# A change to a kernel

A Trainium2 kernel in Tile for eight cores. Each change is traced through the code before it is run; then its result is given, and at the end why.

## The inputs

From the reference program:

~~~python
D_MODEL = 1024
BATCH = 1
SEQ = 512
DEPTH = 2
CHUNK = 64
N_META = 16
N_A_LAYERS = DEPTH // 2
N_B_LAYERS = DEPTH - N_A_LAYERS
CONV_W = 3
HEAD_DIM = 64
N_HEADS = D_MODEL // (2 * HEAD_DIM)
ROT_DIM = HEAD_DIM // 4
ROPE_THETA = 500000.0
Q_BLOCK = 128
N_GROUPS = 4
EXPERTS_PER_GROUP = 8
N_EXPERTS = N_GROUPS * EXPERTS_PER_GROUP
TOP_K = 2
D_EXPERT = 512
ROW_BLOCK = 128
EPS = 1e-6
kernel_name = "yoco_shortconv_diffattn_hiermoe"
_drawn_inputs = setup_float32
def setup_float32(seed: int = 0) -> dict:
    key = jax.random.key(0)
    ks = jax.random.split(key, 24)
    d, f, e = D_MODEL, D_EXPERT, N_EXPERTS
    nrm = lambda k, shp, s: jax.random.normal(k, shp, jnp.float32) * s
    gain = lambda k, shp: 1.0 + 0.02 * jax.random.normal(k, shp, jnp.float32)
    return {
        "x": jax.random.normal(ks[0], (BATCH, SEQ, d), jnp.float32),
        "meta_tokens": nrm(ks[1], (N_META, d), 1.0),
        "a_norm": gain(ks[2], (N_A_LAYERS, d)),
        "a_w_in": nrm(ks[3], (N_A_LAYERS, d, 3 * d), d ** -0.5),
        "a_conv": nrm(ks[4], (N_A_LAYERS, CONV_W, d), CONV_W ** -0.5),
        "a_w_out": nrm(ks[5], (N_A_LAYERS, d, d), d ** -0.5),
        "kv_norm": gain(ks[6], (d,)),
        "w_kv": nrm(ks[7], (d, 2 * d), d ** -0.5),
        "b_norm": gain(ks[8], (N_B_LAYERS, d)),
        "b_w_q": nrm(ks[9], (N_B_LAYERS, d, d), d ** -0.5),
        "b_lambda": nrm(ks[10], (N_B_LAYERS, 4, HEAD_DIM), 0.1),
        "b_subln": gain(ks[11], (N_B_LAYERS, 2 * HEAD_DIM)),
        "b_w_out": nrm(ks[12], (N_B_LAYERS, d, d), d ** -0.5),
        "ffn_norm": gain(ks[13], (DEPTH, d)),
        "r_group": nrm(ks[14], (DEPTH, d, N_GROUPS), d ** -0.5),
        "r_group_b": nrm(ks[15], (DEPTH, N_GROUPS), 0.01),
        "r_expert": nrm(ks[16], (DEPTH, d, e), d ** -0.5),
        "r_expert_b": nrm(ks[17], (DEPTH, e), 0.01),
        "e_gate": nrm(ks[18], (DEPTH, e, d, f), d ** -0.5),
        "e_up": nrm(ks[19], (DEPTH, e, d, f), d ** -0.5),
        "e_down": nrm(ks[20], (DEPTH, e, f, d), f ** -0.5),
        "final_norm": gain(ks[21], (d,)),
    }
def setup_float32(seed=0):
    import zlib
    import numpy as np
    out = dict(_drawn_inputs(seed))
    spreads = {}
    factors = {'b_norm': 3.684,
     'b_subln': 4.117,
     'r_group_b': 8.0,
     'r_expert_b': 3.019,
     'final_norm': 2.749}
    for name, (base, spread) in spreads.items():
        noise = np.random.default_rng([zlib.crc32(name.encode()), seed]).standard_normal(out[name].shape)
        drawn = base * np.exp(spread * noise) if base else spread * noise
        out[name] = __import__('jax').numpy.asarray(drawn.astype(out[name].dtype))
    for name, factor in factors.items():
        out[name] = (out[name] * factor).astype(out[name].dtype)
    return out
def setup_inputs():
    return {k: jnp.asarray(v).astype(jnp.bfloat16) for k, v in setup_float32(0).items()}
~~~

## The kernel

This version passes the check below. Parts that the changes do not touch are left out, as marked.

~~~python
import math
import numpy as np
from concourse import mybir
import concourse.bass as bass
C8 = ("core_a", "core_b", "hbm")
BF = mybir.dt.bfloat16
F32 = mybir.dt.float32
FR = mybir.dt.float32r
ACT = mybir.ActivationFunctionType
# ... lines 10 to 15 stand in the diff
CAP = 64
def input_shard_spec():
    return {
# ... lines 19 to 34 left out
def _small_tables():
# ... lines 36 to 39 left out
            rm[64 * m + d, 64 * m + d + 8] = 1.0
    ident = np.eye(128, dtype=np.float32)
    tri = np.triu(np.ones((128, 128), np.float32), 1)
# ... lines 43 to 48 stand in the diff
    mm = T.matmul
    out = outs[0]
    tab_d = nc.inline_tensor(_small_tables(), name="ctab")
    rot_d = nc.inline_tensor(_rot_tables(), name="crot")
    def sync_dep(inst, other, why):
        tc.add_manual_dep(inst.ins, other.ins.name,
# ... lines 55 to 69 left out
    with cp as cp, wp as wp, st as st:
        S.preload_act_table_set("natural_log_exp_and_others")
        oneb = cp.tile([128, 512], BF, name="oneb")
        V.memset(oneb[:], 1.0)
        onef = cp.tile([128, 128], F32, name="onef")
        V.memset(onef[:], 1.0)
        epst = cp.tile([128, 1], F32, name="epst")
        V.memset(epst[:], EPS)
        def warm(ps, n, cols=512):
            for _ in range(n):
                mm(ps[:, 0:cols], oneb[:, 0:128], oneb[:, 0:cols], start=True, stop=True)
# ... lines 81 to 97 stand in the diff
        srcs = [ins["kv_norm"][:], ins["b_norm"][0], ins["ffn_norm"][0], ins["ffn_norm"][1], ins["final_norm"][:]]
# ... lines 99 to 107 stand in the diff
            chain(nc.sync.dma_start(out=wout[:, 2 * i:2 * i + 2, :], in_=wov[:, 2 * i:2 * i + 2, :]))
        wrb = cp.tile([128, 2, 8, 36], BF, name="wrb")
        rb = cp.tile([66, 2, 36], BF, name="rb")
        lamb = cp.tile([128, 4, 64], BF, name="lamb")
        for l in range(2):
            nc.sync.dma_start(out=wrb[:, l, :, 0:4], in_=ins["r_group"][l].rearrange("(k p) g -> p k g", p=128))
            nc.sync.dma_start(out=wrb[:, l, :, 4:36], in_=ins["r_expert"][l].rearrange("(k p) g -> p k g", p=128))
            nc.sync.dma_start(out=rb[:, l, 0:4], in_=ins["r_group_b"][l:l + 1, :].broadcast_to([66, 4]))
            nc.sync.dma_start(out=rb[:, l, 4:36], in_=ins["r_expert_b"][l:l + 1, :].broadcast_to([66, 32]))
        def expert_pieces(l):
            tiles = {}
            def load(e, nm):
                if nm == "e_down":
                    t = wp.tile([128, 4, D], BF, name="wd")
                    src = ins[nm][l, e].rearrange("(k p) f -> p k f", p=128)
                    parts = [(0, 2), (2, 4)]
                else:
                    t = wp.tile([128, 8, 512], BF, name="wg" if nm == "e_gate" else "wu")
                    src = ins[nm][l, e].rearrange("(k p) f -> p k f", p=128)
# ... lines 127 to 144 left out
        ew0, eg0 = expert_pieces(0)
        issue(eg0, 4)
        idf = tab[:, 0:128]
# ... lines 148 to 155 stand in the diff
        h1 = st.tile([128, 8, 66], F32, name="h1")
        h2 = st.tile([128, 8, 64], F32, name="h2")
# ... lines 158 to 207 stand in the diff
            y = pa.tile([128, 528], F32, name="y")
# ... lines 209 to 220 stand in the diff
                V.tensor_tensor(y[:, so:so + n], y[:, so:so + n], R[:, so:so + n], ALU.mult)
                V.tensor_tensor(z[:, so:so + n], ip[(hf, 0)][:, 0:n], y[:, so:so + n], ALU.mult)
                if hf == 0:
                    zm = z[:, 0:16].rearrange("p (a b) -> p a b", b=2)
                    S.copy(zc[:, :, 0, 64:66], zm)
                    V.tensor_tensor(zc[:, :, 1, 64:66], zm, zc[:, :, 0, 64:66], ALU.subtract)
                c0 = 4 * hf
# ... lines 228 to 245 stand in the diff
        P.tensor_copy(rmr[:], tab[:, 128:256])
        iob = cp.tile([128, CAP], BF, name="iob")
        P.tensor_copy(iob[:], tab[:, 384:384 + CAP])
# ... lines 249 to 257 stand in the diff
                    db = 4 * t + dl
                    for r in range(8):
                        for hl in range(2):
                            i = mm(mp[:, 66 * dl:66 * dl + 66], wout[:, r, 128 * db:128 * db + 128], zr[:, r, hl, :],
                                   start=(r == 0 and hl == 0), stop=(r == 7 and hl == 1))
                            if t + dl + r + hl == 0:
                                fence(i)
                V.tensor_tensor(h0[:, 4 * t:4 * t + 4, :], mp[:, 0:264].rearrange("p (a b) -> p a b", b=66),
                                xoT[:, 4 * t:4 * t + 4, :], ALU.add)
# ... lines 267 to 276 left out
        def att_loads():
            kvv = ins["w_kv"].rearrange("(k p) (s c) -> p k s c", p=128, s=2)
            chain(nc.sync.dma_start(out=wqb[:], in_=ins["b_w_q"][0].rearrange("(k p) c -> p k c", p=128)))
            for s in range(2):
                chain(nc.sync.dma_start(out=wkb[:, :, s, :], in_=kvv[:, :, s, bass.ds(pid * 128, 128)]))
            chain(nc.sync.dma_start(out=rot[:], in_=rot_d[:, :]))
            wv = ins["b_w_out"][0].rearrange("(k p) d -> p k d", p=128)
            for i in range(4):
                chain(nc.sync.dma_start(out=wo[:, 2 * i:2 * i + 2, :], in_=wv[:, 2 * i:2 * i + 2, :]))
            nc.sync.dma_start(out=lamb[:], in_=ins["b_lambda"][:, :, :].rearrange("o a b -> o (a b)").broadcast_to([128, 256]).rearrange("p (a b) -> p a b", a=4))
        gq8 = cp.tile([128, 8], F32, name="gq8")
        gsub = cp.tile([128, 1], F32, name="gsub")
# ... lines 289 to 297 left out
        def lam_prep():
            lv = lamb[:].rearrange("p (a b) c -> p a b c", a=2)
            V.tensor_tensor(lpr[:], lv[:, :, 0, :], lv[:, :, 1, :], ALU.mult)
            V.tensor_reduce(lsum[:], lpr[:], AX.X, ALU.add)
            S.activation(lsum[:], lsum[:], ACT.Exp)
            V.tensor_tensor(lam[:], lsum[:, 1:2], lsum[:, 0:1], ALU.subtract)
            V.tensor_scalar(lam[:], lam[:], -LAM_INIT, None, ALU.add)
        def bc_tok(ap, nt, nb=8):
            return ap.unsqueeze(1).broadcast_to([128, nb, nt])
        def bc_g(ap, nt, nb=8):
            return ap.unsqueeze(2).broadcast_to([128, nb, nt])
        def moe(l, hT, nt, g, ew, hout, hook_fence, hook_mid):
            meta = nt == 66
            nq = 5 if meta else 4
            with tc.sbuf_pool(name=f"moe{l}", bufs=1) as mp_:
                pay = mp_.tile([66, D], BF, name="pay")
# ... lines 314 to 321 left out
                with tc.psum_pool(name=f"psC{l}", bufs=1) as pc:
                    hr = mp_.tile([128, 8, nt], FR, name="hr")
                    sq = mp_.tile([128, 8, nt], BF, name="sq")
                    hb = mp_.tile([128, 8, nt], BF, name="hb")
                    lp = pc.tile([128, 512], F32, name="lp")
                    mp = pc.tile([128, 512], F32, name="mp")
                    tp = pc.tile([128, 1024], BF, name="tpp")
                    wps = pc.tile([128, 512], F32, name="wps")
                    for t in range(2):
                        ks = slice(4 * t, 4 * t + 4)
# ... lines 332 to 334 left out
                        for k in range(4 * t, 4 * t + 4):
                            mm(mp[0:nt, 0:1], sq[:, k, :], oneb[:, 0:1], start=k == 0, stop=k == 7)
                        for k in range(4 * t, 4 * t + 4):
                            T.transpose(tp[0:nt, 128 * k:128 * k + 128], hb[:, k, :], idb[:])
                        for k in range(4 * t, 4 * t + 4):
                            mm(lp[0:nt, 0:36], hr[:, k, :], wr[:, l, k, :], start=k == 0, stop=k == 7)
                    rs = mp_.tile([66, 1], F32, name="rs")
                    S.activation(rs[0:nt], mp[0:nt, 0:1], ACT.Ln, bias=epst[0:nt], scale=1.0 / D)
                    S.activation(rs[0:nt], rs[0:nt], ACT.Exp, scale=-0.5)
# ... lines 344 to 351 stand in the diff
                    pen = mp_.tile([66, 4], F32, name="pen")
                    V.tensor_scalar(pen[0:nt], L[0:nt, 0:4], sm[0:nt, 0:1], 0.0, ALU.add, ALU.is_lt)
                    le = mp_.tile([66, 4, 8], F32, name="le")
                    V.scalar_tensor_tensor(le[0:nt], pen[0:nt].unsqueeze(2).broadcast_to([nt, 4, 8]), -1e30,
                                           L[0:nt, 4:36].rearrange("p (a b) -> p a b", b=8), ALU.mult, ALU.add)
                    lef = le[0:nt].rearrange("p a b -> p (a b)")
                    t8 = mp_.tile([66, 8], F32, name="t8")
                    V.max(t8[0:nt], lef)
                    V.tensor_scalar(sm[0:nt, 2:3], t8[0:nt, 0:1], -1.0, None, ALU.mult)
                    ee = mp_.tile([66, 32], F32, name="ee")
                    S.activation(ee[0:nt], lef, ACT.Exp, bias=sm[0:nt, 2:3])
                    es = mp_.tile([66, 32], F32, name="es")
                    V.scalar_tensor_tensor(es[0:nt], lef, t8[0:nt, 1:2], ee[0:nt], ALU.is_ge, ALU.mult, accum_out=sm[0:nt, 3:4])
                    V.tensor_tensor(sm[0:nt, 4:5], sm[0:nt, 3:4], sm[0:nt, 1:2], ALU.mult)
# ... lines 366 to 372 stand in the diff
                    if meta:
                        ix += cc.remote_dma_broadcast_einops(xmeta[:], pay[64:66, :], remote_sem=cc.sems[0], repeat="R p f -> S (R p) f")
                    ig = cc.remote_dma_broadcast_einops(gall[:], gat[0:64, :], remote_sem=cc.sems[1], rearrange="R (q p) (S e) -> S (R p) q e", sizes={"p": 16, "e": 4})
                    if meta:
                        ig += cc.remote_dma_broadcast_einops(gmeta[:], gat[64:66, :], remote_sem=cc.sems[1], rearrange="R p (S e) -> S (R p) e", sizes={"e": 4})
                    cc.wait_inc(cc.sems[0], ix, acquire=[xall[:]] + ([xmeta[:]] if meta else []))
                    cc.wait_inc(cc.sems[1], ig, acquire=[gall[:]] + ([gmeta[:]] if meta else []))
                V.tensor_copy(gx[:, 0:4, :], gall[:])
                if meta:
# ... lines 382 to 388 left out
                gT = mp_.tile([128, 2, 528], BF, name="gT")
                ysb = mp_.tile([128, 2, D], BF, name="ysb")
                part = [mp_.tile([128, 8, 4, nt], BF, name=f"part{i}") for i in range(2)]
                recv = [mp_.tile([128, 8, 4, nt], BF, name=f"recv{i}") for i in range(2)]
                with tc.psum_pool(name=f"psD{l}", bufs=2) as pd, tc.psum_pool(name=f"psE{l}", bufs=2) as pe, tc.psum_pool(name=f"psF{l}", bufs=1) as pf:
# ... lines 394 to 407 left out
                    for db in range(8):
# ... lines 409 to 414 left out
                        dst = xe[:, db].rearrange("p a b -> p (a b)")
# ... lines 416 to 432 left out
                    def gates_t():
                        for q in range(nq):
                            n = 128 if q < 4 else 16
                            tp = pd.tile([128, 512], BF, name="w")
# ... lines 437 to 439 left out
                    def down(pr):
                        yp = [pf.tile([128, 512], F32, name=f"yp{i}") for i in range(2)]
                        for fb in range(4):
                            for hh in range(2):
                                for ei in range(2):
                                    mm(yp[hh][64 * ei:64 * ei + 64, :], hs[2 * pr + ei][:, fb, :],
                                       ew[(2 * pr + ei, "e_down")][:, fb, 512 * hh:512 * hh + 512], start=fb == 0, stop=fb == 3)
                        V.tensor_copy(ysb[:, pr, 0:512], yp[0][:])
                        S.copy(ysb[:, pr, 512:1024], yp[1][:])
                    gate_up(0)
                    gate_up(1)
# ... lines 451 to 485 stand in the diff
                            ins_ = mm(sp[i][:, 0:4 * nt], idb[:], recv[i][:, r].rearrange("p k t -> p (k t)"), start=r == 0, stop=r == 7)
                        if i == 1:
                            fence(ins_)
                        V.tensor_tensor(hout[:, 4 * i:4 * i + 4, 0:nt], sp[i][:, 0:4 * nt].rearrange("p (k t) -> p k t", t=nt), hT[:, 4 * i:4 * i + 4, 0:nt], ALU.add)
# ... lines 490 to 545 stand in the diff
                qp = pi.tile([128, 512], F32, name="qp")
                vp = pi.tile([128, 512], F32, name="vp")
                vpm = pi.tile([128, 512], F32, name="vpm")
                k2 = pi.tile([128, 512], F32, name="k2")
                q2 = pi.tile([128, 512], F32, name="q2")
                def proj(ps, w, psm, k):
                    x_ = xa[k // 4]
                    mm(ps[:].rearrange("p (r t) -> p r t", r=8), w[:, k], x_[:, :, k % 4, 0:64], start=k == 0, stop=k == 7)
# ... lines 554 to 556 left out
                specs = [(kp, wkr[:, :, 0, :], kpm), (qp, wqr, None), (vp, wkr[:, :, 1, :], vpm)]
# ... lines 558 to 560 left out
                for si, sp_ in enumerate(specs):
                    for k in range(4, 8):
                        i = proj(*sp_, k)
                        if si == 0 and k == 4:
                            fence(i)
# ... lines 566 to 598 stand in the diff
                    nk = 128 * (j + 1)
                    n = nk + 16
                    sst = ap.tile([128, 8], F32, name=f"sst{j % 2}")
                    e = [None, None]
                    for m in range(2):
                        b = 64 * m
                        sp = pj.tile([128, 1024], F32, name="sp")
                        qq = qT[b:b + 64, 128 * j:128 * j + 128]
                        mm(sp[:, 0:nk], qq, kT[b:b + 64, 0:nk], start=True, stop=False)
                        mm(sp[:, nk - 64:nk], mrow[:], oneb[0:1, 0:64], start=False, stop=j == 3)
                        mm(sp[:, nk:nk + 16], qq, kT[b:b + 64, 512:528], start=j == 3, stop=True)
                        V.tensor_reduce(sst[:, m:m + 1], sp[:, 0:n], AX.X, ALU.max, negate=True)
                        et = ap.tile([128, 528], BF, name=f"e{m}{j % 2}")
# ... lines 612 to 659 stand in the diff
                    for r in range(8):
                        i = mm(hp[t][:, 64 * dl:64 * dl + 64], wo[:, r, 128 * db:128 * db + 128], orv[:, r, :], start=r == 0, stop=r == 7)
                        if db + r == 0:
                            fence(i)
                    if dl == 3:
                        V.tensor_tensor(h2[:, 4 * t:4 * t + 4], hp[t][:, 0:256].rearrange("p (k t) -> p k t", t=64), h1[:, 4 * t:4 * t + 4, 0:64], ALU.add)
# ... lines 666 to 668 left out
        moe(1, h2, 64, g_f1, ew1, h3, f1, lambda: None)
        with tc.sbuf_pool(name="fin", bufs=1) as fp, tc.psum_pool(name="psM", bufs=1) as pm:
            sq = fp.tile([128, 8, 64], BF, name="fsq")
            hg = fp.tile([128, 8, 64], BF, name="fhg")
            mp = pm.tile([128, 512], F32, name="fms")
            tp = pm.tile([128, 1024], BF, name="ftp")
            rs = fp.tile([64, 1], F32, name="frs")
            for t in range(2):
                ks = slice(4 * t, 4 * t + 4)
# ... lines 678 to 696 stand in the diff
~~~

## The check

Each version is built for the chip and then run in the instruction-level simulator with its race detector on. The run must end, and the outputs must be finite and agree with the reference within bounds. A version can fail by a data race, a semaphore race, a deadlock, NaN or inf, wrong values, a read of memory that it has not written, or a refusal by the build. The simulator fills memory that was never written with NaN and refuses most reads of bytes that still belong to an earlier tile. Tile gives a tile its slot at its first write; tiles of one tag take their slots in the order in which the code first writes them, while other ready work may be reordered; a deadlock over slots is found when the kernel is built.

## Change 1, to the kernel above

~~~diff
--- before.py
+++ after.py
@@ -10,6 +10,7 @@
 ALU = mybir.AluOpType
 AX = mybir.AxisListType
 G8 = [list(range(8))]
+ENG = mybir.EngineType
 EPS = 1e-6
 LAM_INIT = 0.8 - 0.6 * math.exp(-0.3)
 D = 1024
@@ -43,6 +44,9 @@
     iota = np.broadcast_to(np.arange(1, CAP + 1, dtype=np.float32), (128, CAP))
     return np.ascontiguousarray(np.concatenate([ident, rm, tri, iota], axis=1))
 def kernel(tc, ins, outs):
+    with tc.manual_schedule(engines={ENG.PE, ENG.Activation, ENG.DVE, ENG.Pool}):
+        _kernel(tc, ins, outs)
+def _kernel(tc, ins, outs):
     nc = tc.nc
     V, S, P, T = nc.vector, nc.scalar, nc.gpsimd, nc.tensor
     pid = nc.sync.partition_id()
@@ -81,17 +85,20 @@
         pa_cm = tc.sbuf_pool(name="pa", bufs=1)
         pa = pa_cm.__enter__()
         xt = pa.tile([128, 5, D], BF, name="xt")
-        V.memset(xt[:, 4, :], 0.0)
         tab = cp.tile([128, 384 + CAP], F32, name="tab")
+        va = pa.tile([8, 128], BF, name="va")
         vecs = pa.tile([64, 128], BF, name="vecs")
-        V.memset(vecs[:], 0.0)
         win = pa.tile([128, 8, 3, 128], BF, name="win")
+        xo = pa.tile([66, D], BF, name="xo")
         wv_in = ins["a_w_in"][0].rearrange("(k p) (s c) -> p k s c", p=128, s=3)
+        P.memset(vecs[:], 0.0)
         S.dma_start(out=tab[:], in_=tab_d[:, :])
-        nc.sync.dma_start(out=xt[:, 0:2, :], in_=ins["x"][0, 0:256].rearrange("(q p) d -> p q d", p=128))
+        nc.sync.dma_start(out=xo[0:64, :], in_=ins["x"][0, bass.ds(pid * 64, 64), :])
+        S.dma_start(out=xt[:, 0:2, :], in_=ins["x"][0, 0:256].rearrange("(q p) d -> p q d", p=128))
+        nc.sync.dma_start(out=xo[64:66, :], in_=ins["meta_tokens"][bass.ds(pid * 2, 2), :])
+        S.dma_start(out=va[:], in_=ins["a_norm"][0].rearrange("(k p) -> k p", p=128))
+        nc.sync.dma_start(out=xt[:, 2:4, :], in_=ins["x"][0, 256:512].rearrange("(q p) d -> p q d", p=128))
         S.dma_start(out=xt[0:16, 4, :], in_=ins["meta_tokens"][:, :])
-        nc.sync.dma_start(out=xt[:, 2:4, :], in_=ins["x"][0, 256:512].rearrange("(q p) d -> p q d", p=128))
-        S.dma_start(out=vecs[0:8, :], in_=ins["a_norm"][0].rearrange("(k p) -> k p", p=128))
         for s in (2, 1, 0):
             nc.sync.dma_start(out=win[:, :, s, :], in_=wv_in[:, :, s, bass.ds(pid * 128, 128)])
         nc.sync.dma_start(out=vecs[48:51, :], in_=ins["a_conv"][0][:, bass.ds(pid * 128, 128)])
@@ -99,9 +106,6 @@
         for i, sv in enumerate(srcs):
             P.dma_start(out=vecs[8 * i + 8:8 * i + 16, :], in_=sv.rearrange("(k p) -> k p", p=128))
         P.dma_start(out=vecs[51:52, :], in_=ins["b_subln"][0:1, :])
-        xo = pa.tile([66, D], BF, name="xo")
-        nc.sync.dma_start(out=xo[0:64, :], in_=ins["x"][0, bass.ds(pid * 64, 64), :])
-        nc.sync.dma_start(out=xo[64:66, :], in_=ins["meta_tokens"][bass.ds(pid * 2, 2), :])
         wout = pa.tile([128, 8, D], BF, name="wout")
         wov = ins["a_w_out"][0].rearrange("(k p) d -> p k d", p=128)
         for i in range(4):
@@ -148,8 +152,6 @@
         idb = cp.tile([128, 128], BF, name="idb")
         V.tensor_copy(idb[:], idf)
         winr = pa.tile([128, 8, 3, 128], FR, name="winr")
-        for s in (2, 1, 0):
-            P.tensor_copy(winr[:, :, s, :], win[:, :, s, :])
         vec = cp.tile([128, 64], F32, name="vec")
         xoT = cp.tile([128, 8, 66], F32, name="xoT")
         h0 = st.tile([128, 8, 66], F32, name="h0")
@@ -158,50 +160,52 @@
         h3 = st.tile([128, 8, 64], F32, name="h3")
         with tc.psum_pool(name="psA", bufs=2) as tpp, tc.psum_pool(name="psA2", bufs=1) as ipp:
             ip = {(hf, s): ipp.tile([128, 512], F32, name=f"ip{hf}{s}") for hf in range(2) for s in range(3)}
-            warm(ip[(1, 0)], 14)
-            pv = tpp.tile([128, 512], BF, name="tp")
-            T.transpose(pv[:, 0:64], vecs[:], idb[0:64, 0:64])
-            ga = pa.tile([128, 8], F32, name="ga")
-            V.tensor_copy(ga[:], pv[:, 0:8])
-            ms = pa.tile([128, 5], F32, name="ms")
-            junk = pa.tile([128, 2, D], BF, name="junk")
-            xT = pa.tile([128, 8, 528], FR, name="xT")
-            def inproj(s, hf, k):
-                o, nn = (0, 272) if hf == 0 else (272, 256)
-                mm(ip[(hf, s)][:, 0:nn], winr[:, k, s, :], xT[:, k, o:o + nn], start=k == 0, stop=k == 7)
-            for k in range(8):
-                tp = tpp.tile([128, 528], BF, name="tp")
-                for q in range(5):
-                    n, o = (128, 16 + 128 * q) if q < 4 else (16, 0)
-                    T.transpose(tp[:, o:o + n], xt[0:n, q, 128 * k:128 * k + 128], idb[0:n, 0:n])
-                if k % 2 == 0:
-                    V.tensor_scalar(xT[:, k, :], tp[:], ga[:, k:k + 1], None, ALU.mult)
-                else:
-                    S.activation(xT[:, k, :], tp[:], ACT.Copy, scale=ga[:, k:k + 1])
-            for q in (4, 0, 1, 2, 3):
-                S.activation(junk[:, q % 2, :], xt[:, q, :], ACT.Square, accum_out=ms[:, q:q + 1])
-            S.activation(ms[:], ms[:], ACT.Ln, bias=epst[:], scale=1.0 / D)
+            warm(ip[(1, 0)], 12)
+            ms = pa.tile([66, 1], F32, name="ms")
+            junk = pa.tile([66, D], BF, name="junk")
+            diag = pa.tile([66, 66], F32, name="diag")
+            rown = pa.tile([128, 66], F32, name="rown")
+            ra0 = pa.tile([128, 8, 66], F32, name="ra0")
+            S.activation(junk[:], xo[:], ACT.Square, accum_out=ms[:])
+            S.activation(ms[:], ms[:], ACT.Ln, bias=epst[0:66], scale=1.0 / D)
             S.activation(ms[:], ms[:], ACT.Exp, scale=-0.5)
-            for k in range(8):
-                for hf in range(2):
-                    inproj(2, hf, k)
-            diag = pa.tile([128, 5, 128], F32, name="diag")
-            V.tensor_tensor(diag[:], idf.unsqueeze(1).broadcast_to([128, 5, 128]), ms[:].unsqueeze(2).broadcast_to([128, 5, 128]), ALU.mult)
+            P.tensor_scalar(diag[:], idf[0:66, 0:66], ms[:], None, ALU.mult)
+            rp = tpp.tile([128, 512], F32, name="tp")
+            mm(rp[:, 0:66], onef[0:66, :], diag[:], start=True, stop=True)
+            S.copy(rown[:], rp[:, 0:66])
+            with tc.collective(replica_groups=G8, shared_outs=[ra0[:]], sems=1) as cc:
+                inc = cc.remote_dma_broadcast_einops(ra0[:], rown[:], remote_sem=cc.sems[0], repeat="R p f -> S p R f")
+                pv = tpp.tile([128, 512], BF, name="tp")
+                T.transpose(pv[:, 0:8], va[:], idb[0:8, 0:8])
+                ga = pa.tile([128, 8], F32, name="ga")
+                V.tensor_copy(ga[:], pv[:, 0:8])
+                xT = pa.tile([128, 8, 528], FR, name="xT")
+                for s in (2, 1, 0):
+                    P.tensor_copy(winr[:, :, s, :], win[:, :, s, :])
+                def inproj(s, hf, k):
+                    o, nn = (0, 272) if hf == 0 else (272, 256)
+                    mm(ip[(hf, s)][:, 0:nn], winr[:, k, s, :], xT[:, k, o:o + nn], start=k == 0, stop=k == 7)
+                for k in range(8):
+                    tp = tpp.tile([128, 528], BF, name="tp")
+                    for q in range(5):
+                        n, o = (128, 16 + 128 * q) if q < 4 else (16, 0)
+                        T.transpose(tp[:, o:o + n], xt[0:n, q, 128 * k:128 * k + 128], idb[0:n, 0:n])
+                    if k % 2 == 0:
+                        V.tensor_scalar(xT[:, k, :], tp[:], ga[:, k:k + 1], None, ALU.mult)
+                    else:
+                        S.activation(xT[:, k, :], tp[:], ACT.Copy, scale=ga[:, k:k + 1])
+                for kk in range(2):
+                    op = tpp.tile([128, 512], BF, name="tp")
+                    for k in range(4):
+                        T.transpose(op[:, 66 * k:66 * k + 66], xo[:, 128 * (4 * kk + k):128 * (4 * kk + k) + 128], idb[0:66, 0:66])
+                    S.copy(xoT[:, 4 * kk:4 * kk + 4, :].rearrange("p a b -> p (a b)"), op[:, 0:264])
+                cc.wait_inc(cc.sems[0], inc, acquire=[ra0[:]])
             R = pa.tile([128, 528], F32, name="R")
             R2 = pa.tile([128, 528], F32, name="R2")
-            for k in range(8):
-                for hf in range(2):
-                    inproj(1, hf, k)
-            rp = tpp.tile([128, 512], F32, name="tp")
-            for q in range(4):
-                mm(rp[:, 128 * q:128 * q + 128], onef[:], diag[:, q, :], start=True, stop=True)
-            S.copy(R[:, 16:528], rp[:])
-            rp2 = tpp.tile([128, 512], F32, name="tp")
-            mm(rp2[:, 0:16], onef[0:16, :], diag[0:16, 4, 0:16], start=True, stop=True)
-            S.copy(R[:, 0:16], rp2[:, 0:16])
+            P.tensor_copy(R[:, 16:528].rearrange("p (r t) -> p r t", r=8), ra0[:, :, 0:64])
+            P.tensor_copy(R[:, 0:16].rearrange("p (r t) -> p r t", r=8), ra0[:, :, 64:66])
             S.activation(R2[:], R[:], ACT.Square)
             cw = vec[:, 48:51]
-            V.tensor_copy(vec[:], pv[:, 0:64])
             cu = pa.tile([128, 2 + 528], F32, name="cu")
             V.memset(cu[:, 0:2], 0.0)
             zc = pa.tile([128, 8, 2, 66], BF, name="zc")
@@ -209,12 +213,19 @@
             z = pa.tile([128, 528], F32, name="z")
             tt = pa.tile([128, 528], F32, name="tt")
             for hf in range(2):
+                so, n = (0, 272) if hf == 0 else (272, 256)
+                for k in range(8):
+                    inproj(2, hf, k)
+                if hf == 0:
+                    pv = tpp.tile([128, 512], BF, name="tp")
+                    T.transpose(pv[:, 0:64], vecs[:], idb[0:64, 0:64])
+                    V.tensor_copy(vec[:], pv[:, 0:64])
+                V.tensor_tensor(tt[:, so:so + n], ip[(hf, 2)][:, 0:n], R2[:, so:so + n], ALU.mult)
+                for k in range(8):
+                    inproj(1, hf, k)
+                V.tensor_tensor(cu[:, 2 + so:2 + so + n], ip[(hf, 1)][:, 0:n], tt[:, so:so + n], ALU.mult)
                 for k in range(8):
                     inproj(0, hf, k)
-            for hf in range(2):
-                so, n = (0, 272) if hf == 0 else (272, 256)
-                V.tensor_tensor(tt[:, so:so + n], ip[(hf, 2)][:, 0:n], R2[:, so:so + n], ALU.mult)
-                V.tensor_tensor(cu[:, 2 + so:2 + so + n], ip[(hf, 1)][:, 0:n], tt[:, so:so + n], ALU.mult)
                 S.activation(y[:, so:so + n], cu[:, 2 + so:2 + so + n], ACT.Copy, scale=cw[:, 2:3])
                 V.scalar_tensor_tensor(y[:, so:so + n], cu[:, 1 + so:1 + so + n], cw[:, 1:2], y[:, so:so + n], ALU.mult, ALU.add)
                 V.scalar_tensor_tensor(y[:, so:so + n], cu[:, so:so + n], cw[:, 0:1], y[:, so:so + n], ALU.mult, ALU.add)
@@ -228,18 +239,12 @@
                 zv = z[:, 16 + 256 * hf:272 + 256 * hf].rearrange("p (a b) -> p a b", b=64)
                 S.copy(zc[:, c0:c0 + 4, 0, 0:64], zv)
                 V.tensor_tensor(zc[:, c0:c0 + 4, 1, 0:64], zv, zc[:, c0:c0 + 4, 0, 0:64], ALU.subtract)
-            for kk in range(2):
-                op = tpp.tile([128, 512], BF, name="tp")
-                for k in range(4):
-                    T.transpose(op[:, 66 * k:66 * k + 66], xo[:, 128 * (4 * kk + k):128 * (4 * kk + k) + 128], idb[0:66, 0:66])
-                S.copy(xoT[:, 4 * kk:4 * kk + 4, :].rearrange("p a b -> p (a b)"), op[:, 0:264])
+            warm(ip[(0, 2)], 16)
         g_kv, g_b, g_f0, g_f1, g_fin = [vec[:, 8 * i:8 * i + 8] for i in range(1, 6)]
         def a2a(dst, src):
             with tc.collective(replica_groups=G8, shared_outs=[dst], sems=1) as cc:
                 inc = cc.remote_dma_broadcast_einops(dst, src, remote_sem=cc.sems[0], rearrange="R P S F -> S P R F")
                 cc.wait_inc(cc.sems[0], inc, acquire=[dst])
-        zr = pa.tile([128, 8, 2, 66], BF, name="zr")
-        a2a(zr[:].rearrange("p r t c -> p r (t c)"), zc[:].rearrange("p r t c -> p r (t c)"))
         trib = cp.tile([128, 128], BF, name="trib")
         P.tensor_copy(trib[:], tab[:, 256:384])
         rmr = cp.tile([128, 128], FR, name="rmr")
@@ -249,9 +254,9 @@
         wr = cp.tile([128, 2, 8, 36], FR, name="wr")
         for l, g in ((0, g_f0), (1, g_f1)):
             P.tensor_tensor(wr[:, l], wrb[:, l], g.unsqueeze(2).broadcast_to([128, 8, 36]), ALU.mult)
+        zr = pa.tile([128, 8, 2, 66], BF, name="zr")
+        a2a(zr[:].rearrange("p r t c -> p r (t c)"), zc[:].rearrange("p r t c -> p r (t c)"))
         with tc.psum_pool(name="psB", bufs=1) as pb:
-            wps = pb.tile([128, 512], F32, name="wps")
-            warm(wps, 12)
             for t in range(2):
                 mp = pb.tile([128, 512], F32, name=f"mp{t}")
                 for dl in range(4):
@@ -344,8 +349,8 @@
                     sm = mp_.tile([66, 8], F32, name="sm")
                     L = mp_.tile([66, 36], F32, name="L")
                     S.activation(pay[0:nt, 0:512], tp[0:nt, 0:512], ACT.Copy, scale=rs[0:nt])
+                    V.tensor_scalar(pay[0:nt, 512:1024], tp[0:nt, 512:1024], rs[0:nt], None, ALU.mult)
                     V.scalar_tensor_tensor(L[0:nt], lp[0:nt, 0:36], rs[0:nt], rb[0:nt, l, :], ALU.mult, ALU.add)
-                    V.tensor_scalar(pay[0:nt, 512:1024], tp[0:nt, 512:1024], rs[0:nt], None, ALU.mult)
                     V.tensor_reduce(sm[0:nt, 0:1], L[0:nt, 0:4], AX.X, ALU.max, negate=True)
                     eg = mp_.tile([66, 4], F32, name="eg")
                     S.activation(eg[0:nt], L[0:nt, 0:4], ACT.Exp, bias=sm[0:nt, 0:1], accum_out=sm[0:nt, 1:2])
@@ -366,7 +371,7 @@
                     V.reciprocal(sm[0:nt, 5:6], sm[0:nt, 4:5])
                     V.tensor_scalar(gat[0:nt], es[0:nt], sm[0:nt, 5:6], None, ALU.mult)
                     S.preload_act_table_set("exp_and_others")
-                    warm(wps, 20)
+                    warm(wps, 32)
                 outsl = [xall[:], gall[:]] + ([xmeta[:], gmeta[:]] if meta else [])
                 with tc.collective(replica_groups=G8, shared_outs=outsl, sems=2) as cc:
                     ix = cc.remote_dma_broadcast_einops(xall[:], pay[0:64, :], remote_sem=cc.sems[0], repeat="R (q p) f -> S (R p) q f", sizes={"p": 16})
@@ -451,35 +456,41 @@
                     gate_up(2)
                     down(0)
                     gate_up(3)
+                    hook_mid()
                     S.preload_act_table_set("natural_log_exp_and_others")
                     gates_t()
                     down(1)
-                    hook_mid()
                     mt = None
                     if meta:
                         mt = pf.tile([128, 512], F32, name="mt")
-                    for hf in range(2):
-                        for dl in range(4):
-                            db = 4 * hf + dl
-                            cpn = pd.tile([128, 512], F32, name="w")
-                            for pr in range(2):
-                                mm(cpn[:], ysb[:, pr, 128 * db:128 * db + 128], gT[:, pr, 0:512], start=pr == 0, stop=pr == 1)
+                    with tc.collective(replica_groups=G8, shared_outs=[recv[0][:], recv[1][:]], sems=2) as cc:
+                        incs = []
+                        for hf in range(2):
+                            for dl in range(4):
+                                db = 4 * hf + dl
+                                cpn = pd.tile([128, 512], F32, name="w")
+                                for pr in range(2):
+                                    mm(cpn[:], ysb[:, pr, 128 * db:128 * db + 128], gT[:, pr, 0:512], start=pr == 0, stop=pr == 1)
+                                if meta:
+                                    for pr in range(2):
+                                        mm(mt[:, 16 * db:16 * db + 16], ysb[:, pr, 128 * db:128 * db + 128], gT[:, pr, 512:528], start=pr == 0, stop=pr == 1)
+                                src = cpn[:].rearrange("p (q s t) -> p s q t", q=4, s=8)
+                                dst = part[hf][:, :, dl, 0:64].rearrange("p s (q t) -> p s q t", q=4)
+                                if db % 2 == 0:
+                                    V.tensor_copy(dst, src)
+                                else:
+                                    S.copy(dst, src)
                             if meta:
-                                for pr in range(2):
-                                    mm(mt[:, 16 * db:16 * db + 16], ysb[:, pr, 128 * db:128 * db + 128], gT[:, pr, 512:528], start=pr == 0, stop=pr == 1)
-                            src = cpn[:].rearrange("p (q s t) -> p s q t", q=4, s=8)
-                            dst = part[hf][:, :, dl, 0:64].rearrange("p s (q t) -> p s q t", q=4)
-                            if db % 2 == 0:
-                                V.tensor_copy(dst, src)
-                            else:
-                                S.copy(dst, src)
-                        if meta:
-                            V.tensor_copy(part[hf][:, :, :, 64:66].rearrange("p s k t -> p k s t"),
-                                          mt[:, 64 * hf:64 * hf + 64].rearrange("p (k s t) -> p k s t", k=4, s=8))
-                        a2a(recv[hf][:].rearrange("p r k t -> p r (k t)"), part[hf][:].rearrange("p r k t -> p r (k t)"))
+                                V.tensor_copy(part[hf][:, :, :, 64:66].rearrange("p s k t -> p k s t"),
+                                              mt[:, 64 * hf:64 * hf + 64].rearrange("p (k s t) -> p k s t", k=4, s=8))
+                            incs.append(cc.remote_dma_broadcast_einops(
+                                recv[hf][:].rearrange("p r k t -> p r (k t)"), part[hf][:].rearrange("p r k t -> p r (k t)"),
+                                remote_sem=cc.sems[hf], rearrange="R P S F -> S P R F"))
+                        for hf in range(2):
+                            cc.wait_inc(cc.sems[hf], incs[hf], acquire=[recv[hf][:]])
                 with tc.psum_pool(name=f"psG{l}", bufs=1) as pg:
                     wps = pg.tile([128, 512], F32, name="wps")
-                    warm(wps, 12)
+                    warm(wps, 14)
                     sp = [pg.tile([128, 512], F32, name=f"sp{i}") for i in range(2)]
                     for i in range(2):
                         for r in range(8):
@@ -490,56 +501,51 @@
         ew1, eg1 = expert_pieces(1)
         def f0():
             issue(eg0, 30)
+            att_loads()
         def m0():
-            att_loads()
             att_prep()
         moe(0, h0, 66, g_f0, ew0, h1, f0, m0)
         with tc.sbuf_pool(name="att", bufs=1) as ap:
             xr = ap.tile([128, 8, 66], FR, name="xr")
             sqa = ap.tile([128, 8, 66], BF, name="sqa")
             xa = [ap.tile([128, 8, 4, 66], FR, name=f"xa{i}") for i in range(2)]
-            ra = ap.tile([128, 8, 66], F32, name="ra")
             rs = ap.tile([128, 66], F32, name="rsa")
+            mrow = ap.tile([1, 128], BF, name="mrow")
+            P.memset(mrow[:], 0.0)
+            P.memset(mrow[:, 0:64], -1e30)
             with tc.psum_pool(name="psH", bufs=1) as ph:
                 mp = ph.tile([128, 512], F32, name="ams")
                 wps = ph.tile([128, 512], F32, name="wps")
                 for t in range(2):
                     ks = slice(4 * t, 4 * t + 4)
-                    S.copy(xr[:, ks], h1[:, ks])
-                    with tc.collective(replica_groups=G8, shared_outs=[xa[t][:]], sems=1) as cc:
-                        inc = cc.remote_dma_broadcast_einops(xa[t][:].rearrange("p r k t -> p r (k t)"), xr[:, ks].rearrange("p k t -> p (k t)"), remote_sem=cc.sems[0], repeat="R p f -> S p R f")
-                        cc.wait_inc(cc.sems[0], inc, acquire=[xa[t][:]])
                     S.activation(sqa[:, ks], h1[:, ks], ACT.Square)
                     for k in range(4 * t, 4 * t + 4):
                         mm(mp[:, 0:66], oneb[:, 0:128], sqa[:, k, :], start=k == 0, stop=k == 7)
                 S.activation(rs[:], mp[:, 0:66], ACT.Ln, bias=epst[:], scale=1.0 / D)
                 S.activation(rs[:], rs[:], ACT.Exp, scale=-0.5)
-                with tc.collective(replica_groups=G8, shared_outs=[ra[:]], sems=1) as cc:
-                    inc = cc.remote_dma_broadcast_einops(ra[:], rs[:], remote_sem=cc.sems[0], repeat="R p f -> S p R f")
-                    cc.wait_inc(cc.sems[0], inc, acquire=[ra[:]])
-                warm(wps, 12)
+                lam_prep()
+                with tc.collective(replica_groups=G8, shared_outs=[xa[0][:], xa[1][:]], sems=2) as cc:
+                    incs = []
+                    for t in range(2):
+                        ks = slice(4 * t, 4 * t + 4)
+                        V.tensor_tensor(xr[:, ks], h1[:, ks], bc_tok(rs[:], 66, 4), ALU.mult)
+                        incs.append(cc.remote_dma_broadcast_einops(xa[t][:].rearrange("p r k t -> p r (k t)"), xr[:, ks].rearrange("p k t -> p (k t)"), remote_sem=cc.sems[t], repeat="R p f -> S p R f"))
+                    for t in range(2):
+                        cc.wait_inc(cc.sems[t], incs[t], acquire=[xa[t][:]])
+                warm(wps, 20)
             cosT, sinT = rot[:, 0:528], rot[:, 528:1056]
-            cosR = ap.tile([128, 528], F32, name="cosR")
-            sinR = ap.tile([128, 528], F32, name="sinR")
-            raq, ram = ra[:, :, 0:64], ra[:, :, 64:66]
-            def v64(ap_):
-                return ap_[:, 0:512].rearrange("p (r t) -> p r t", r=8)
-            def v2(ap_):
-                return ap_[:, 512:528].rearrange("p (r t) -> p r t", r=8)
-            P.tensor_tensor(v64(cosR), v64(cosT), raq, ALU.mult)
-            P.tensor_tensor(v2(cosR), v2(cosT), ram, ALU.mult)
-            V.tensor_tensor(v64(sinR), v64(sinT), raq, ALU.mult)
-            V.tensor_tensor(v2(sinR), v2(sinT), ram, ALU.mult)
             qT = ap.tile([128, 512], BF, name="qT")
             kT = ap.tile([128, 528], BF, name="kT")
             vt = ap.tile([128, 528], BF, name="vt")
             vn = ap.tile([128, 5, 128], BF, name="vn")
             qs = ap.tile([128, 512], FR, name="qs")
             ks = ap.tile([128, 528], FR, name="ks")
-            t1 = ap.tile([128, 528], F32, name="t1")
-            t2 = ap.tile([128, 528], F32, name="t2")
-            t3 = ap.tile([128, 512], F32, name="t3")
-            t4 = ap.tile([128, 512], F32, name="t4")
+            t1 = ap.tile([128, 528], BF, name="t1")
+            t2 = ap.tile([128, 528], BF, name="t2")
+            t3 = ap.tile([128, 512], BF, name="t3")
+            t4 = ap.tile([128, 512], BF, name="t4")
+            oT = ap.tile([128, 512], F32, name="oT")
+            ors = ap.tile([128, 512], F32, name="ors")
             with tc.psum_pool(name="psI", bufs=1) as pi:
                 kp = pi.tile([128, 512], F32, name="kp")
                 kpm = pi.tile([128, 512], F32, name="kpm")
@@ -566,33 +572,29 @@
                     if si == 0:
                         S.copy(ks[:, 0:512], kp[:])
                         S.copy(ks[:, 512:528], kpm[:, 0:16])
+                        V.tensor_tensor(t1[:, 0:512], kp[:], cosT[:, 0:512], ALU.mult)
+                        V.tensor_tensor(t1[:, 512:528], kpm[:, 0:16], cosT[:, 512:528], ALU.mult)
                     elif si == 1:
-                        S.copy(qs[:], qp[:])
                         mm(k2[:], rmr[:], ks[:, 0:512], start=True, stop=True)
                         mm(kpm[:, 16:32], rmr[:], ks[:, 512:528], start=True, stop=True)
+                        S.copy(qs[:], qp[:])
+                        V.tensor_tensor(t2[:, 0:512], k2[:], sinT[:, 0:512], ALU.mult)
+                        V.tensor_tensor(t2[:, 512:528], kpm[:, 16:32], sinT[:, 512:528], ALU.mult)
+                        P.tensor_tensor(t3[:], qs[:].bitcast(F32), cosT[:, 0:512], ALU.mult)
+                        V.tensor_tensor(kT[:], t1[:], t2[:], ALU.add)
+                mm(q2[:], rmr[:], qs[:], start=True, stop=True)
+                S.copy(vt[:, 0:512], vp[:])
+                S.copy(vt[:, 512:528], vpm[:, 0:16])
                 issue(eg1, 12)
-                mm(q2[:], rmr[:], qs[:], start=True, stop=True)
-                P.tensor_tensor(t1[:], ks[:].bitcast(F32), cosR[:], ALU.mult)
-                P.tensor_tensor(t3[:], qs[:].bitcast(F32), cosR[:, 0:512], ALU.mult)
-                V.tensor_tensor(t2[:, 0:512], k2[:], sinR[:, 0:512], ALU.mult)
-                V.tensor_tensor(t2[:, 512:528], kpm[:, 16:32], sinR[:, 512:528], ALU.mult)
-                V.tensor_tensor(kT[:], t1[:], t2[:], ALU.add)
-                V.tensor_tensor(t4[:], q2[:], sinR[:, 0:512], ALU.mult)
+                V.tensor_tensor(t4[:], q2[:], sinT[:, 0:512], ALU.mult)
                 V.tensor_tensor(qT[:], t3[:], t4[:], ALU.add)
-                V.tensor_tensor(v64(vt), vp[:].rearrange("p (r t) -> p r t", r=8), raq, ALU.mult)
-                V.tensor_tensor(v2(vt), vpm[:, 0:16].rearrange("p (r t) -> p r t", r=8), ram, ALU.mult)
-                lam_prep()
                 tv = pi.tile([128, 1024], BF, name="tv")
                 for q in range(5):
                     n = 128 if q < 4 else 16
                     T.transpose(tv[0:n, 128 * q:128 * q + 128], vt[:, 128 * q:128 * q + n], idb[:])
                 S.copy(vn[:, 0:4, :].rearrange("p a b -> p (a b)"), tv[:, 0:512])
                 S.copy(vn[0:16, 4, :], tv[0:16, 512:640])
-            mrow = ap.tile([1, 128], BF, name="mrow")
-            P.memset(mrow[:], 0.0)
-            P.memset(mrow[:, 0:64], -1e30)
-            oT = t1[:, 0:512]
-            with tc.psum_pool(name="psJ", bufs=2) as pj, tc.psum_pool(name="psK", bufs=1) as pk:
+            with tc.psum_pool(name="psJ", bufs=2) as pj, tc.psum_pool(name="psK", bufs=1) as pk, tc.psum_pool(name="psT", bufs=3) as pt:
                 op = pk.tile([128, 512], F32, name="op")
                 es_ = {}
                 def scores(j):
@@ -612,48 +614,67 @@
                         e[m] = et
                         S.activation(et[:, 0:n], sp[:, 0:n], ACT.Exp, bias=sst[:, m:m + 1], accum_out=sst[:, 2 + m:3 + m])
                     es_[j] = (e, sst)
-                def attend(j):
-                    nk = 128 * (j + 1)
-                    n = nk + 16
+                dgs = {}
+                def diags(j):
                     e, sst = es_[j]
+                    dg = ap.tile([128, 2, 128], BF, name=f"dg{j % 2}")
                     V.reciprocal(sst[:, 4:6], sst[:, 2:4])
                     V.tensor_tensor(sst[:, 6:7], sst[:, 5:6], lam[:], ALU.mult)
-                    V.tensor_scalar(e[1][:, 0:n], e[1][:, 0:n], sst[:, 6:7], None, ALU.mult)
-                    V.scalar_tensor_tensor(e[0][:, 0:n], e[0][:, 0:n], sst[:, 4:5], e[1][:, 0:n], ALU.mult, ALU.add)
-                    ta = pk.tile([128, 1024], BF, name="ta")
+                    V.tensor_scalar(dg[:, 0, :], idb[:], sst[:, 4:5], None, ALU.mult)
+                    V.tensor_scalar(dg[:, 1, :], idb[:], sst[:, 6:7], None, ALU.mult)
+                    dgs[j] = dg
+                ats = {}
+                def attend_t(j):
+                    nk = 128 * (j + 1)
+                    e, sst = es_[j]
+                    dg = dgs[j]
+                    ta = pt.tile([128, 512], F32, name="ta")
                     for kb in range(j + 1):
-                        T.transpose(ta[:, 128 * kb:128 * kb + 128], e[0][:, 128 * kb:128 * kb + 128], idb[:])
-                    T.transpose(ta[0:16, 512:640], e[0][:, nk:nk + 16], idb[:])
+                        for m in range(2):
+                            mm(ta[:, 128 * kb:128 * kb + 128], e[m][:, 128 * kb:128 * kb + 128], dg[:, m, :], start=m == 0, stop=m == 1)
+                    tm = ta[0:16, nk:nk + 128] if j < 3 else pt.tile([128, 512], F32, name="ta")[0:16, 0:128]
+                    for m in range(2):
+                        mm(tm, e[m][:, nk:nk + 16], dg[:, m, :], start=m == 0, stop=m == 1)
                     aT = ap.tile([128, 640], BF, name=f"aT{j % 2}")
                     S.copy(aT[:, 0:nk], ta[:, 0:nk])
-                    S.copy(aT[0:16, 512:640], ta[0:16, 512:640])
+                    V.tensor_copy(aT[0:16, 512:640], tm)
+                    ats[j] = aT
+                def attend_v(j):
+                    aT = ats[j]
                     oc = op[:, 128 * j:128 * j + 128]
                     for kb in range(j + 1):
                         mm(oc, vn[:, kb, :], aT[:, 128 * kb:128 * kb + 128], start=kb == 0, stop=False)
                     mm(oc, vn[0:16, 4, :], aT[0:16, 512:640], start=False, stop=True)
                 scores(3)
                 scores(2)
-                attend(3)
+                diags(3)
+                attend_t(3)
                 scores(1)
-                attend(2)
+                diags(2)
+                attend_v(3)
+                attend_t(2)
                 scores(0)
-                attend(1)
-                attend(0)
-                V.tensor_copy(oT, op[:])
+                diags(1)
+                attend_v(2)
+                attend_t(1)
+                diags(0)
+                attend_v(1)
+                attend_t(0)
+                attend_v(0)
+                V.tensor_copy(oT[:], op[:])
                 osq = ap.tile([128, 512], BF, name="osq")
                 S.activation(osq[:], op[:], ACT.Square)
-                om = pk.tile([128, 512], F32, name="om")
+                om = pt.tile([128, 512], F32, name="ta")
                 mm(om[:], oneb[:, 0:128], osq[:], start=True, stop=True)
-                ors = t2[:, 0:512]
-                S.activation(ors, om[:], ACT.Ln, bias=epst[:], scale=1.0 / 128)
-                S.activation(ors, ors, ACT.Exp, scale=-0.5)
+                S.activation(ors[:], om[:], ACT.Ln, bias=epst[:], scale=1.0 / 128)
+                S.activation(ors[:], ors[:], ACT.Exp, scale=-0.5)
                 osd = ap.tile([128, 8, 64], BF, name="osd")
-                V.scalar_tensor_tensor(osd[:].rearrange("p a b -> p (a b)"), oT, gsub[:], ors, ALU.mult, ALU.mult)
+                V.scalar_tensor_tensor(osd[:].rearrange("p a b -> p (a b)"), oT[:], gsub[:], ors[:], ALU.mult, ALU.mult)
             orv = ap.tile([128, 8, 64], BF, name="orv")
             a2a(orv[:], osd[:])
             with tc.psum_pool(name="psL", bufs=1) as pl:
                 wps = pl.tile([128, 512], F32, name="wps")
-                warm(wps, 10)
+                warm(wps, 8)
                 hp = [pl.tile([128, 512], F32, name=f"hp{i}") for i in range(2)]
                 for db in range(8):
                     t, dl = db // 4, db % 4
@@ -678,19 +699,20 @@
                 S.activation(sq[:, ks], h3[:, ks], ACT.Square)
                 V.tensor_tensor(hg[:, ks], h3[:, ks], bc_g(g_fin[:, ks], 64, 4), ALU.mult)
                 for k in range(4 * t, 4 * t + 4):
-                    mm(mp[0:64, 0:1], sq[:, k, :], oneb[:, 0:1], start=k == 0, stop=k == 7)
+                    mm(mp[0:64, 0:1], sq[:, k, :].rearrange("d (p q) -> d q p", q=4), oneb[:, 0:1], start=k == 0, stop=k == 7)
                 for k in range(4 * t, 4 * t + 4):
-                    T.transpose(tp[0:64, 128 * k:128 * k + 128], hg[:, k, :], idb[:])
+                    T.transpose(tp[0:64, 128 * k:128 * k + 128], hg[:, k, :].rearrange("d (p q) -> d q p", q=4), idb[:])
             S.activation(rs[:], mp[0:64, 0:1], ACT.Ln, bias=epst[0:64], scale=1.0 / D)
             S.activation(rs[:], rs[:], ACT.Exp, scale=-0.5)
-            osb = fp.tile([64, D], BF, name="osb")
-            V.tensor_scalar(osb[:, 0:512], tp[0:64, 0:512], rs[:], None, ALU.mult)
-            S.activation(osb[:, 512:1024], tp[0:64, 512:1024], ACT.Copy, scale=rs[:])
-            fin = fp.tile([128, 4, D], BF, name="fin")
-            with tc.collective(replica_groups=G8, shared_outs=[fin[:]], sems=1) as cc:
-                inc = cc.remote_dma_broadcast_einops(fin[:], osb[:], remote_sem=cc.sems[0], repeat="R (q p) f -> S (R p) q f", sizes={"p": 16})
-                cc.wait_inc(cc.sems[0], inc, acquire=[fin[:]])
-            ov = out[0].rearrange("(r q p) f -> r p q f", r=8, p=16)
-            for r in range(8):
-                (nc.sync if r % 2 == 0 else nc.scalar).dma_start(out=ov[r], in_=fin[16 * r:16 * r + 16, :, :])
+            osb = [fp.tile([64, 512], BF, name=f"osb{i}") for i in range(2)]
+            fin = [fp.tile([128, 4, 512], BF, name=f"fin{i}") for i in range(2)]
+            ov = out[0].rearrange("(p q) f -> p q f", q=4)
+            with tc.collective(replica_groups=G8, shared_outs=[fin[0][:], fin[1][:]], sems=2) as cc:
+                S.activation(osb[0][:], tp[0:64, 0:512], ACT.Copy, scale=rs[:])
+                V.tensor_scalar(osb[1][:], tp[0:64, 512:1024], rs[:], None, ALU.mult)
+                incs = [cc.remote_dma_broadcast_einops(fin[i][:], osb[i][:], remote_sem=cc.sems[i], repeat="R (q p) f -> S (R p) q f", sizes={"p": 16}) for i in range(2)]
+                for i in range(2):
+                    cc.wait_inc(cc.sems[i], incs[i], acquire=[fin[i][:]])
+            for i in range(2):
+                (nc.sync if i == 0 else nc.scalar).dma_start(out=ov[:, :, 512 * i:512 * i + 512], in_=fin[i][:])
         wa_cm.__exit__(None, None, None)
~~~

### Trace

1. Hunks in order.
- `kernel` wraps `_kernel` in `manual_schedule` for PE, Activation, DVE and Pool.
- Prologue: `va` and an earlier `xo`; the memset of `xt[:, 4, :]` is gone; `vecs` is zeroed on Pool and loses the a_norm rows.
- psA: each core norms its own 66 rows and sends `rown` into `ra0`; `vec` is written inside the `hf` loop; input projections are regrouped.
- The zr exchange moves below `wr`; psB loses `wps`.
- moe: `pay` order, warm counts, `hook_mid` ahead of `down(1)`, one two-semaphore collective for `recv`.
- Attention: `xr` is pre-scaled; cosR, sinR and ra go; t1 to t4 become bf16.
- Scores: transposes become matmuls against `dg`; tag `ta` sits in psT with 3 buffers.
- End: token order within a core changes; output goes in two halves.

2. Removed initialisations. Does anything read rows 16 to 127 of `xt[:, 4]`? The whole-tile Square is deleted, and the transpose reads `xt[0:n, q, ...]` with n=16 for q=4, exactly what the meta DMA writes. `vecs` rows 0:8 and 52:64 remain zero from `P.memset(vecs[:], 0.0)`. `va` is filled whole, and `T.transpose(pv[:, 0:8], va[:], idb[0:8, 0:8])` gives `ga` its eight columns. Gains start at `vec[:, 8:16]`, so the zero columns 0:8 are not used as a gain.

3. Late `vec`. `cw = vec[:, 48:51]` is only a view. At hf=0, `V.tensor_copy(vec[:], pv[:, 0:64])` precedes `S.activation(y..., scale=cw[:, 2:3])`; `wr`, which uses g_f0 and g_f1, comes after the loop.

4. Row norm. `ms` is [66,1]; `diag` is [66,66] on Pool, all SBUF, so the no-PSUM rule for GpSimd holds. The matmul with `onef[0:66, :]` gives every partition the 66 values. `ra0[p, R, f]` is copied as r*64+t into `R[:, 16:528]` and r*2+t into `R[:, 0:16]`; `xo` holds tokens 64*pid+t and meta rows 2*pid+t. The orders agree.

5. psA slots. Tag `tp` has 2 buffers, plus six `ip` banks: 8. Written in order: rp, pv, tp for k=0..7, two op, then pv. Each is consumed by an earlier-written copy before its slot returns (rp by `S.copy(rown...)`, pv by `ga`), so in-order engines meet no backward dependency. The final `warm(ip[(0, 2)], 16)` comes after the reads by `tt` at hf=0, and nothing reads it afterwards.

6. In-order engines against collectives. Could Pool sit on a wait whose sender is behind it? In the psA block the send precedes the winr copies and the wait; every core follows the same order. For `recv`, send 0 and send 1 both precede either wait, on `cc.sems[0]` and `cc.sems[1]` separately, so neither increment can satisfy the other's wait. The xa and fin collectives have the same shape.

7. `hook_mid` before `down(1)`. att_prep now holds Pool until the attention weights arrive; `f0` issues `issue(eg0, 30)` and then att_loads. The printed order gives `down(0)` before the hook, and only experts 2 and 3 still need their down weights. The wp buffer counts and att_prep's body are left out; no printed line makes those loads wait on `down(1)`.

8. Pre-scaled `xr`. `bc_tok(rs[:], 66, 4)` is [128,4,66], matching `h1[:, ks]`. The scale used to enter through cosR, sinR and the vt products, all now unscaled, so it is applied once. `S.copy(vt[:, 0:512], vp[:])` agrees. Each V op has at most one PSUM input: `kp` with cosT, `k2` with sinT. Pool takes `qs` and cosT, both SBUF. psI keeps eight tags, one bank each. In kpm, `mm(kpm[:, 16:32]...)` starts after 0:16 finished accumulating; the start flag clears bits, not data, as the Trainium skill's PSUM page states, so V's and S's reads of 0:16 remain valid.

9. Attention space: psJ is 2 slots of 4 KiB, 4 banks; psK 1; psT 3; total 8. SBUF shrinks: cosR, sinR and ra go, t1 to t4 halve; oT, ors and dg add less.

10. Attention order by hand. scores(3), scores(2), diags(3), attend_t(3), scores(1): slots e01 and e11 were last read by attend_t(3), sst1 by diags(3). scores(0) reuses j=2's, after attend_t(2). dg1 returns at diags(1), after attend_t(3); aT1 at attend_t(1), after attend_v(3); aT0 at attend_t(0), after attend_v(2). `ta`: two for j=3, one for j=2, the fourth reuses one of j=3's two, already copied. No cycle.

11. Values. `mm(ta..., e[m], dg[:, m, :])` yields e[m] transposed times the row scale; the two products sum m=0 and m=1, with `lam` negative already. Each kb pair closes before the next start flag. For j=2, `tm` is columns 384:512, within the bank; for j=3 it is a second tile. In `op`, the four column groups run one after another, so a start flag never clears a group still open. The bf16 `dg` rounds a row's scale by about 0.2 to 0.4 percent, of the order of the former bf16 `e` products.

12. Shared banks. S reads `ta[:, 0:nk]` while V reads `tm` in the same bank for j<3. A raw overlap would be a collision on that same page; Tile serialises two engines on one bank of a tensor. The same covers S and V on `kp` and on the final `tp`.

13. Final order. `"d (p q) -> d q p"` makes row 16q+p hold token 4p+q, for both `mp` and `tp`. The send gives `fin[16R+p, q]`, token 64R+4p+q; `ov` maps partition P, q to 4P+q with P=16R+p: equal. Is a stationary operand with two free dims legal? The Trainium skill's SBUF page takes partitions from dim 0 and lets later dims be element steps; 4 by 16 gives 64 columns, matching 64 output rows. The builder's own shape test is not visible.

14. Weighing. No printed line produces a fault. The riskiest new access is the strided stationary read in the last transposes, closed for values by the match between `ov` and the permuted rows; the next is the hook ahead of `down(1)`, where deciding lines are left out. The forecast is a pass, with residual risk of a build refusal or a deadlock under the fixed order.

Verdict before the run: it passes the check (chance of passing: 75 in 100).

### Result

The version was refused by the build.

~~~text
AssertionError: matmul: the stationary operand (lhsT) lowers to [[512, 128], [1, 4], [4, 16]], which must be a [K, M] pattern with exactly one free dimension (got 3 dims including the partition dim); slice or rearrange lhsT so its free dims merge (the compiler back end: "RHS AP can only have one free dimension")
~~~

## Trying a fix

Step 13 of the trace raised the builder's shape test and left it open. The message's [512, 128] is a row of 8*64 elements over 128 partitions; [1, 4], [4, 16] are q and p from `"d (p q) -> d q p"`, on `sq[:, k, :]` and `hg[:, k, :]`. Permuting while writing both tiles leaves plain 64-column slices.

~~~diff
--- before.py
+++ after.py
@@ -697,10 +697,11 @@
             for t in range(2):
                 ks = slice(4 * t, 4 * t + 4)
-                S.activation(sq[:, ks], h3[:, ks], ACT.Square)
-                V.tensor_tensor(hg[:, ks], h3[:, ks], bc_g(g_fin[:, ks], 64, 4), ALU.mult)
+                S.activation(sq[:, ks].rearrange("d k (q p) -> d k q p", q=4), h3[:, ks].rearrange("d k (p q) -> d k q p", q=4), ACT.Square)
                 for k in range(4 * t, 4 * t + 4):
-                    mm(mp[0:64, 0:1], sq[:, k, :].rearrange("d (p q) -> d q p", q=4), oneb[:, 0:1], start=k == 0, stop=k == 7)
+                    V.tensor_scalar(hg[:, k, :].rearrange("d (q p) -> d q p", q=4), h3[:, k, :].rearrange("d (p q) -> d q p", q=4), g_fin[:, k:k + 1], None, ALU.mult)
                 for k in range(4 * t, 4 * t + 4):
-                    T.transpose(tp[0:64, 128 * k:128 * k + 128], hg[:, k, :].rearrange("d (p q) -> d q p", q=4), idb[:])
+                    mm(mp[0:64, 0:1], sq[:, k, :], oneb[:, 0:1], start=k == 0, stop=k == 7)
+                for k in range(4 * t, 4 * t + 4):
+                    T.transpose(tp[0:64, 128 * k:128 * k + 128], hg[:, k, :], idb[:])
             S.activation(rs[:], mp[0:64, 0:1], ACT.Ln, bias=epst[0:64], scale=1.0 / D)
             S.activation(rs[:], rs[:], ACT.Exp, scale=-0.5)
~~~

Column 16q+p of `sq` and `hg` now holds token 4p+q, so both TensorE reads have one free dimension and the rows still match `ov`. The Square reads three free dimensions, as the `part` copies on the same engine do; each gain is a [128, 1] scalar. No tile or bank is added. The refusal came before scheduling and simulation, so a deadlock around `hook_mid` or a race may still be hidden; a pass is more likely than not. Chance of passing: 77 in 100.

The patched version passed the check.

The run confirms that one-free-dimension slices of `sq` and `hg` are accepted, and that the printed row order and the rest of change 1 pass the check; the patched version was not run on a chip. The patch cures the fault for the check. It gives up the two four-block gain multiplies on Vector, now eight of one block each. The two TensorE reads were mended together, so neither was tested alone. The printed lines show no other place to mend.

## Why change 1 failed

The deciding rule comes from the build: outside DoubleRow, a matmul's stationary operand is `[K, M]`, with exactly one free dimension after lowering. Dimensions with a count above 1, as both have here, merge only when the outer step equals the inner step times the inner count. Here that would need an outer step of 16*4 = 64, and it is 1. Before change 1 the plain slices `sq[:, k, :]` and `hg[:, k, :]`, one run of 64 each, kept the rule.

On a chip. The build refuses this version, so no program exists and nothing reaches a chip.

The trace in hindsight. Step 13 has the token order right, but it did not settle legality. It asked "Is a stationary operand with two free dims legal?", then leaned on the SBUF page, "lets later dims be element steps", and on 64 columns matching 64 rows, while noting that the builder's own test was not visible. That page rule says where an operand's addresses fall; whether the builder accepts the pattern as TensorE weights is a separate question.

The printed code gave a warning. Other printed stationary operands, such as `oneb[:, 0:128]`, `hr[:, k, :]`, `wout[:, r, 128 * db:128 * db + 128]` and `vn[:, kb, :]`, have one free dim, so these two views were a new kind of operand. The Trainium skill's TensorE page also describes the weights for fast load by a single column step.

Step 14's "No printed line produces a fault" is false, since these views produce one. It closed the access "for values" and left legality to its residual risk of a build refusal. The deadlock it also feared did not appear: the patched version keeps the fixed order and the early `hook_mid`, and passes.

Step 6 treats `cc.wait_inc` as something Pool could sit on. By default it executes nothing; this core's later accesses to the acquired buffers wait.

To carry over. When a change passes a rearranged view as the stationary operand of a matmul or as the input of a TensorE transpose, write out its [step, count] pairs and check that all free dims merge into one. If they do not, look for a way to do the permutation in the instruction that writes the tile.
